# A change to a kernel

A Trainium2 kernel in raw Bass. Each change is traced through the code before it is run; then its result is given, and at the end why.

## The inputs

From the reference program:

~~~python
D_MODEL = 1024
BATCH = 1
SEQ = 1024
DEPTH = 2
SSM_WIDTH = D_MODEL // 2
SSM_GROUP = 16
SSM_GROUPS = SSM_WIDTH // SSM_GROUP
SSM_STATE = 64
DT_MIN = 1e-3
DT_MAX = 1e-1
N_HEADS = 8
QK_NOPE = 64
QK_ROPE = 32
QK_DIM = QK_NOPE + QK_ROPE
V_DIM = 64
Q_LORA = 256
KV_LORA = 128
ROPE_BASE = 10000.0
Q_BLOCK = 128
D_FF = -(-8 * D_MODEL // (3 * 256)) * 256
N_MOD = 6
EPS = 1e-6
IN_SIZES = (SSM_WIDTH, Q_LORA, KV_LORA, QK_ROPE, D_MODEL, D_MODEL)
IN_COLS = SSM_WIDTH + Q_LORA + KV_LORA + QK_ROPE + 2 * D_MODEL
kernel_name = "hybrid_s5_mla_adaln_trunk"
~~~

The reference program's inputs, by name, type and shape:

~~~text
x: float32 [1, 1024, 1024]
c: float32 [1, 1024]
positions: int32 [1, 1024]
w_ada: float32 [2, 1024, 6144]
b_ada: float32 [2, 6144]
norm1_g: float32 [2, 1024]
w_in: float32 [2, 1024, 2976]
ssm_a_re: float32 [2, 32, 64]
ssm_a_im: float32 [2, 32, 64]
ssm_log_dt: float32 [2, 32]
ssm_b_re: float32 [2, 32, 64, 16]
ssm_b_im: float32 [2, 32, 64, 16]
ssm_c_re: float32 [2, 32, 16, 64]
ssm_c_im: float32 [2, 32, 16, 64]
ssm_d: float32 [2, 512]
w_glu: float32 [2, 512, 512]
b_glu: float32 [2, 512]
w_a_out: float32 [2, 512, 1024]
q_norm_g: float32 [2, 256]
w_uq: float32 [2, 256, 768]
kv_norm_g: float32 [2, 128]
w_uk: float32 [2, 128, 512]
w_uv: float32 [2, 128, 512]
w_b_out: float32 [2, 512, 1024]
w_out: float32 [2, 1024, 1024]
norm2_g: float32 [2, 1024]
w_gate: float32 [2, 1024, 2816]
w_up: float32 [2, 1024, 2816]
w_down: float32 [2, 2816, 1024]
final_g: float32 [1024]
~~~

## The kernel

This version passes the check below. Parts that the changes do not touch are left out, as marked.

~~~python
from contextlib import ExitStack
import math
import numpy as np
import concourse.bass as bass
from concourse import mybir
from concourse.alu_op_type import AluOpType as ALU
ACT = mybir.ActivationFunctionType
F32 = mybir.dt.float32
F32R = mybir.dt.float32r
BF16 = mybir.dt.bfloat16
I32 = mybir.dt.int32
P = 128
# ... lines 13 to 27 left out
    def __init__(self, sem, per_layer, before=0):
        self.sem, self.per_layer, self.before = sem, per_layer, before
    def at(self, l, n):
        return l * self.per_layer + (n + self.before)
# ... lines 32 to 48 left out
def column_rows(c, b_ada, norm1_g, norm2_g, b_glu, q_norm_g, kv_norm_g, final_g):
    rows = np.zeros((P, b_ada.shape[0], ROWS), np.float32)
# ... lines 51 to 67 left out
def trunk(nc, x, c, positions, pos_q, row_consts, state_space, rope_const, w_ada, w_in, w_glu, w_a_out, w_uq, w_uk, w_uv,
          w_b_out, w_out, w_gate, w_up, w_down, out):
    DEPTH, _, D = w_ada.shape
    SEQ = x.shape[1]
    KT = D // P
    TT = SEQ // P
    HALF = SEQ // 2
# ... lines 75 to 85 left out
    U_U = 0
# ... lines 87 to 96 left out
    U_FFN = 50
    UNITS = U_FFN + 2
# ... lines 99 to 109 stand in the diff
    assert UNITS % 2 == 0
    xs_dram = nc.dram_tensor("xs_scratch", (P, KT, SEQ), F32, kind="Internal").ap()
# ... lines 112 to 114 left out
    mask_dram = nc.dram_tensor("mask_scratch", (P, TT, SEQ), BF16, kind="Internal").ap()
# ... lines 116 to 119 left out
    with ctx:
# ... lines 121 to 131 left out
        mean_col, eps_col, sgn, nsgn = (columns[:, j:j + 1] for j in range(4))
# ... lines 133 to 138 left out
        a1 = sb("a1", [P, KT])
        a2 = sb("a2", [P, KT])
# ... lines 141 to 175 left out
        x_sb = sb("x_sb", [P, KT, SEQ])
# ... lines 177 to 192 left out
        sq_sum = sb("sq_sum", [P, SEQ])
        place(24)
        sq_ring = sb("sq_ring", [P, 4, HALF])
# ... lines 196 to 198 left out
        rb = sb("rb", [P, SEQ])
# ... lines 200 to 306 left out
        half = sb("half", [P, SEQ])
# ... lines 308 to 312 left out
        ps = ctx.enter_context(nc.psum_tensor("ps", [P, 8, 512], F32))
# ... lines 314 to 316 left out
        def count(name, per_layer, before=0, credit=0):
            counter = Count(ctx.enter_context(nc.semaphore(name)), per_layer, before + credit)
            if credit:
                credits.append((counter, credit))
            return counter
# ... lines 322 to 341 left out
        sq_ready = [count("sq0_ready", 2 * KT), count("sq1_ready", 2 * KT)]
        sq_added = [count("sq0_added", 2 * (KT - 1)), count("sq1_added", 2 * (KT - 1))]
        sq_mm = count("sq_mm", 4)
# ... lines 345 to 351 stand in the diff
        out_half = count("out_half", 2)
        pcol_ready = count("pcol_ready", 1)
# ... lines 354 to 437 left out
        slot_used = [count("slot0_used", 2 * LAST + 1), count("slot1_used", 2 * LAST),
# ... lines 439 to 442 left out
        e_hi = count("e_hi", 16)
        e1_ready = count("e1_ready", 4)
        e_ready = count("e_ready", 12)
# ... lines 446 to 453 left out
        fin_t = count("fin_t", 0)
        out_done = count("out_done", 0)
        def wait(eng, counter, l, n):
            if counter.at(l, n) > 0:
                eng.wait_ge(counter.sem, counter.at(l, n))
# ... lines 459 to 475 left out
        PLAIN = [(lambda t: t, lambda t: t)]
# ... lines 477 to 486 left out
        def block_number(f, name):
            if f == 1:
                return PLAIN_BLOCKS.index(name)
            return 9 * (f - 1) - 3 + (LAST_BLOCKS if f == LAST else BLOCKS).index(name)
        def block_slot(f, name):
# ... lines 492 to 498 stand in the diff
        def block_view(tile, s, j=None):
            view = tile[:, s // 2, (s % 2) * HALF:(s % 2 + 1) * HALF]
            return view if j is None else view[:, j * P:(j + 1) * P]
        def block_hi_part(act, l, f, name, i=0):
            s, r = block_slot(f, name), RAW_SLOT[name]
            if name in SUMS:
                act.wait_ge(block_sum.sem, block_sum.at(l, 4 * (f - 2) + SUMS.index(name) + 1) + 8 * i)
            else:
                act.wait_ge(blocks_loaded[r].sem, blocks_loaded[r].at(l, 16 * f) + 32 * i)
            if f == 1 and name in ("A12", "A22"):
                act.wait_ge(unit_used.sem, unit_used.at(l, U_FFN + 1 + (name == "A22")))
            else:
                act.wait_ge(slot_used[s].sem, slot_used[s].at(l, block_free(f, name)) + SLOT_STEP[s] * i)
            act.activation(block_view(whi, s), blocks[:, r, :], ACT.Copy).then_inc(block_hi.sem, 1)
        def block_lo_part(pool, l, f, name, i=0):
            s, r = block_slot(f, name), RAW_SLOT[name]
            pool.wait_ge(block_hi.sem, block_hi.at(l, block_number(f, name) + 1) + 18 * i)
            pool.tensor_tensor(block_view(wlo, s), blocks[:, r, :], block_view(whi, s).bitcast(F32), ALU.subtract)\
                .then_inc(block_lo.sem, 1)
        def tail_hi_part(act, l, name):
            r, j = RAW_SLOT[name], TAIL_PLACE[name]
            act.wait_ge(blocks_loaded[r].sem, blocks_loaded[r].at(l, 16 * (LAST + name.endswith("END"))))
            act.wait_ge(slot_used[1].sem, slot_used[1].at(l, 2 * LAST - 1))
            act.activation(e1_hi[:, j, :], blocks[:, r, :], ACT.Copy).then_inc(block_hi.sem, 1)
        def tail_lo_part(pool, l, name):
            r, j = RAW_SLOT[name], TAIL_PLACE[name]
            pool.wait_ge(block_hi.sem, block_hi.at(l, block_number(LAST, name) + 1))
            pool.wait_ge(slot_used[0].sem, slot_used[0].at(l, 2 * LAST + 1))
            pool.tensor_tensor(e3_hi[:, j, :], blocks[:, r, :], e1_hi[:, j, :].bitcast(F32), ALU.subtract)\
                .then_inc(block_lo.sem, 1)
        def split_hi(act, l, n, q=0, pieces=PLAIN):
            s = n % 2
            act.wait_ge(raw_loaded[s].sem, raw_loaded[s].at(l, 32 * (n // 2 + 1)) + 32 * q)
            if l and n == 0:
                act.wait_ge(slot_used[1].sem, slot_used[1].at(l - 1, 2 * LAST))
            elif l and n == 1:
                act.wait_ge(slot_used[2].sem, slot_used[2].at(l - 1, 3 * LAST + 1))
# ... lines 536 to 540 left out
        def split_lo(pool, l, n, q=0, pieces=PLAIN):
            s = n % 2
            pool.wait_ge(w_hi_done.sem, w_hi_done.at(l, n + 1) + 2 * q)
            for dst, src in pieces:
                last = pool.tensor_tensor(dst(wlo[:, s, :]), src(raw[:, s, :]), dst(whi[:, s, :].bitcast(F32)),
                                          ALU.subtract)
            last.then_inc(w_lo_done.sem, 1)
# ... lines 548 to 566 left out
        STEPS = 2 * TT * PAIRS
        U_ORDER = ((2, 0), (2, 1), (0, 0), (0, 1), (1, 0), (1, 1), (3, 0), (3, 1))
        U_BANK = ((2, 3), (4, 5), (0, 1), (7, 6))
# ... lines 570 to 575 stand in the diff
            if o == 3:
                return t_late[:, (k + 4) % 8, :]
            return t_ring[:, h_number(o, k) % 4, :]
# ... lines 579 to 599 left out
        def half_cols(t):
            return slice(t * HALF, (t + 1) * HALF)
        def tile_products(pe, s, bank, hi, lo, kts, n_cols=P, col=0, first=True, last=True):
# ... lines 603 to 605 left out
            for wk, xk in kts:
                end = products(pe, [ps[:, bank, :], ps[:, bank + 1, :]], view_h[:, wk, col:col + P],
# ... lines 608 to 883 left out
        def _(pool):
# ... lines 885 to 888 left out
            def add_squares(l, occ, t, k):
                wait(pool, sq_ready[t], l, KT * occ + k + 1)
                if k == 1:
                    wait(pool, sq_mm, l, 2 * occ + t - 1)
                else:
                    wait(pool, sq_added[t], l, (KT - 1) * occ + k - 1)
                total = sq_sum[:, half_cols(t)]
                pool.tensor_tensor(total, sq_ring[:, 2 * t, :] if k == 1 else total, sq_ring[:, 2 * t + k % 2, :],
                                   ALU.add).then_inc(sq_added[t].sem, 1)
            for l in range(DEPTH):
# ... lines 899 to 951 left out
                def head_norm(i, head):
                    rows, n = slice(64 * head, 64 * head + 64), 2 * i + head
# ... lines 954 to 956 left out
                def head_lo(i, head):
                    rows, n = slice(64 * head, 64 * head + 64), 2 * i + head
# ... lines 959 to 1008 left out
                for n in range(KT - 2):
                    split_lo(pool, l, U_OUT + n + 2)
                    if n:
                        for t in range(2):
                            add_squares(l, 1, t, n)
                add_squares(l, 1, 0, KT - 2)
                add_squares(l, 1, 0, KT - 1)
                split_lo(pool, l, U_FFN)
# ... lines 1017 to 1023 stand in the diff
                    pool.tensor_tensor(lo, value, hi.bitcast(F32), ALU.subtract).then_inc(e_ready.sem, 1)
                def unit_lows(f, i=0):
                    for name in BLOCKS[4:]:
                        block_lo_part(pool, l, f, name, i)
                    for name in BLOCKS[:3 if f == LAST - 1 else 4]:
# ... lines 1029 to 1047 stand in the diff
                    for f in (2, 3):
                        unit_lows(f, i)
                unit_lows(LAST - 1)
                for name in LAST_BLOCKS[3:]:
                    if name in TAIL_PLACE:
                        tail_lo_part(pool, l, name)
                    else:
# ... lines 1055 to 1064 stand in the diff
            def mean_squares(l, o):
                occ, half = divmod(o, 2)
                wait(pe, sq_added[half], l, (KT - 1) * (occ + 1))
                for t in range(4 * half, 4 * half + 4):
                    last = pe.matmul(ps[:, 6, t:t + 1], sq_sum[:, t * P:(t + 1) * P], mean_col[:, :],
                                     start=True, stop=True)
                last.then_inc(sq_mm.sem, 1)
            def norm_scale(l, o):
# ... lines 1073 to 1079 stand in the diff
            for half in range(2):
                if half:
                    wait(pe, std_ready, 0, 1)
                for k in range(KT):
                    pe.wait_ge(sq_ready[half].sem, k + 1)
                    for t in range(4):
# ... lines 1086 to 1088 left out
                        if t == 2 and k == KT - 1:
                            last.then_inc(sq_added[half].sem, 1)
                    if k == KT - 1:
                        last.then_inc(sq_mm.sem, 1)
                    elif k:
                        last.then_inc(sq_added[half].sem, 1)
                    if half and k == 3:
                        norm_scale(0, 0)
            for l in range(DEPTH):
# ... lines 1098 to 1111 left out
                for k in range(U_FIRST):
                    wait(pe, h_ready, l, h_number(0, k) + 1)
                    u_products(k, [(ct, 0) for ct in U_TILES])
# ... lines 1115 to 1120 stand in the diff
                    last = u_products(k, [(ct, 1) for ct in U_TILES])
                    if k % 2:
# ... lines 1123 to 1161 left out
                def s5_part(h):
                    b, part = divmod(h - S5_LAG[l], 4)
                    if 0 <= b < 8 and part != 2:
                        (batch_transposes, batch_states, None, batch_outputs)[part](b)
                def half_unit(u, b, half):
                    end = tile_products(pe, u % 2, b, h_hi, h_lo, [(k, k) for k in range(4 * half, 4 * half + 4)],
# ... lines 1168 to 1184 left out
                def latent_squares(side):
                    wait(pe, lat_sq_ready, l, 1 + 2 * side)
                    tiles = LATENTS[side]
                    for a in tiles:
                        for t in range(TT):
                            last = pe.matmul(ps[:, 2 * side, t:t + 1], lat_sq[:, LAT_SQ[a], t * P:(t + 1) * P], mean_col[:, :],
                                             start=(a == tiles[0] and t == 0), stop=(a == tiles[-1]),
                                             skip_group_check=True)
# ... lines 1193 to 1315 left out
                for a in range(2):
                    unit_ready(pe, l, U_GLU + a)
                    for kts in (Y_ORDER[:2], Y_ORDER[2:]) if a == 0 else (Y_ORDER,):
                        if a == 0:
                            wait(pe, y_ready, l, 2 if kts[0] == 0 else 4)
                        for nn in range(2):
                            if 2 * a + nn == 3:
                                wait(pe, o_sum, l, 4 * PAIRS)
                            for k in kts:
                                end = glu_products(a, nn, k)
                            if kts[-1] == Y_ORDER[-1]:
                                end[1].then_inc((glu_mm, unit_used)[nn].sem, 1)
                for t in range(KT):
# ... lines 1329 to 1337 left out
                    for k in range(4):
                        if t == 0:
                            wait(pe, yg_ready, l, k + 1)
                        end = tile_products(pe, j, 4 * j, yg_hi, yg_lo, [(k, k)], first=(k == 0), last=(k == 3))
                    end[1].then_inc(unit_used.sem, 1)
                for n in range(KT - 2):
                    unit_ready(pe, l, U_OUT + n)
                    wait(pe, wo_ev, l, n - 1)
                    for k in range(KT):
                        if n == 0:
                            wait(pe, mg_ready, l, KT if k == KT - 1 else KT - 1)
                        end = tile_products(pe, n % 2, 2 * (n % 2), mg_hi, mg_lo, [(k, k)],
# ... lines 1350 to 1376 left out
                def block_product(f, name, i, banks):
# ... lines 1378 to 1380 left out
                    for j, (x_h, x_l) in enumerate(FACTORS[name]):
# ... lines 1382 to 1384 left out
                        end = pe.matmul(bank, w_l, x_h, start=False, stop=(j == 3), skip_group_check=added)
                    end.then_inc(slot_used[s].sem, 1)
                def down_tiles(f, i, banks, tiles):
                    side = (f - 1) % 2
                    for d in tiles:
# ... lines 1390 to 1397 left out
                        end = products(pe, [ps[:, b, :], ps[:, b + 1, :]], block_view(whi, s, d % 4),
# ... lines 1399 to 1401 left out
                        end[1].then_inc((slot_used[s] if d % 4 == 3 else dn_mm).sem, 1)
                def ffn_unit(f, i=0):
                    up_banks, down_banks = 4 * (f % 2), 4 - 4 * (f % 2)
                    pe.wait_ge(dn_ev.sem, dn_ev.at(l, KT * (f - 2) + 7) + 2 * KT * i)
                    block_product(f, "A11", i, up_banks)
# ... lines 1407 to 1409 left out
                    block_product(f, "S1", i, up_banks)
                    pe.wait_ge(p1_copied.sem, p1_copied.at(l, f - 1) + 2 * i)
# ... lines 1412 to 1422 stand in the diff
                        wait(pe, e_ready, l, 12)
                    pe.wait_ge(c_sum.sem, c_sum.at(l, 5 * (f - 2) + 2) + 10 * i)
                    block_product(f, "A22", i, up_banks)
                    down_tiles(f, i, down_banks, (6, 7))
                    pe.wait_ge(c_sum.sem, c_sum.at(l, 5 * (f - 2) + 3) + 10 * i)
                    block_product(f, "S4", i, up_banks)
                def plain_part(name, t):
                    if t == 0:
                        block_ready(1, name, 0)
                    s, k = PLAIN_SLOT[name], 4 * (name in ("A12", "A22"))
                    bank = ps[:, 4 + t + 2 * (name in ("A21", "A22")), :]
                    for j in range(4):
                        w_h, w_l, cols_ = block_view(whi, s, j), block_view(wlo, s, j), half_cols(t)
                        pe.matmul(bank, w_h, h_hi[:, k + j, cols_], start=k + j == 0, stop=False)
                        pe.matmul(bank, w_h, h_lo[:, k + j, cols_], start=False, stop=False)
                        end = pe.matmul(bank, w_l, h_hi[:, k + j, cols_], start=False, stop=k + j == KT - 1)
# ... lines 1439 to 1453 stand in the diff
                    plain_part("A22", 1)
                def tail_products(half, d, part):
                    j, hid = TAIL_PLACE[f"DN{d // 4}" + ("", "_END")[part]], 1 - LAST % 2 if part == 0 else LAST % 2
                    cols_ = slice((d % 4) * P, (d % 4 + 1) * P)
                    end = products(pe, [ps[:, TAIL_BANK[half][d], :]], e1_hi[:, j, cols_], e3_hi[:, j, cols_],
                                   [(hid_hi[hid][:, half_cols(half)], hid_lo[hid][:, half_cols(half)])],
                                   part == 0, part == 1)[0]
                    if part:
# ... lines 1462 to 1467 stand in the diff
                    block_product(LAST, "A11", 0, 4)
                    pe.wait_ge(dn_ev.sem, dn_ev.at(l, KT * (LAST - 1)))
                    block_product(LAST, "S1", 0, 4)
                    pe.wait_ge(p1_copied.sem, p1_copied.at(l, LAST - 1))
                    block_product(LAST, "A12", 0, 4)
# ... lines 1473 to 1490 left out
                    for d in (4, 5):
                        tail_products(0, d, 1)
                    for d in (6, 7):
                        bank_evicted(d - 6)
                        for part in range(2):
# ... lines 1496 to 1502 stand in the diff
                            bank_evicted(before)
# ... lines 1504 to 1518 stand in the diff
                            unit_ready(pe, l, U_FFN + w_i)
                        wait(pe, h_ready, l, KT * (2 + t) + k + 1)
                        last = tile_half(pe, w_i, 2 * w_i + t, t, h_hi, h_lo, k, k == 0, k == KT - 1)
                        if t and k == 3:
                            last.then_inc(slot_used[2 * w_i].sem, 1)
# ... lines 1524 to 1544 left out
                with pe.Fori(0, (LAST - 3) // 2) as i:
                    for f in (2, 3):
# ... lines 1547 to 1561 stand in the diff
            def copy(dst, src):
                return act.activation(dst, src, ACT.Copy)
# ... lines 1564 to 1568 left out
            def square(l, occ, t, k, tile=None):
                wait(act, sq_added[t], l, (KT - 1) * occ + (max(k - 2, 1) if k >= 2 else 0))
                act.activation(sq_ring[:, 2 * t + k % 2, :], x_sb[:, k if tile is None else tile, half_cols(t)], ACT.Square)\
                    .then_inc(sq_ready[t].sem, 1)
            def norm_std(l, o):
                t = 4 * (o % 2)
                wait(act, sq_mm, l, o + 1)
                act.activation(std[:, 0, t:t + 4], ps[:, 6, t:t + 4], ACT.Sqrt, bias=eps_col[:, :])\
# ... lines 1577 to 1583 stand in the diff
                act.activation(h_hi[:, k, half_cols(o % 2)], t_tile(o, k), ACT.Identity,
                               bias=mod[:, 3 * (o // 2), k:k + 1]).then_inc(h_hi_done.sem, 1)
# ... lines 1586 to 1593 left out
            act.activation(ang_k[:, :], half[:, :], ACT.Sin).then_inc(act_const.sem, 1)
# ... lines 1595 to 1612 left out
            for l in range(DEPTH):
                act.dma_start(xs_dram, x_sb[:, :, :]).then_inc(x_spilled.sem, 16)
# ... lines 1615 to 1669 left out
                def s5_part(h):
                    b, part = divmod(h - S5_LAG[l], 4)
# ... lines 1672 to 1751 left out
                def head_hi(i, head):
                    rows = slice(64 * head, 64 * head + 64)
# ... lines 1754 to 1838 left out
                for part, tiles in enumerate((slice(0, 2), slice(2, KT))):
                    act.dma_start(x_sb[:, tiles, :], xs_dram[:, tiles, :]).then_inc(x_back[part].sem, 16)
                for n in range(KT - 2):
                    split_hi(act, l, U_OUT + n + 2)
                    wait(act, wo_ev, l, n + 1)
                    if n == 0:
                        for part in x_back:
                            wait(act, part, l, 16)
# ... lines 1847 to 1850 left out
                    square(l, 1, 0, n)
# ... lines 1852 to 1858 stand in the diff
                    hidden_hi(l, 2, k)
# ... lines 1860 to 1862 left out
                for k in range(3, 6):
                    hidden_hi(l, 2, k)
# ... lines 1865 to 1871 stand in the diff
                        wait(act, e1_sum, l, j + 1)
# ... lines 1873 to 1881 stand in the diff
                def first_silu(t):
                    if t == 0:
                        wait(act, unit_used, l, U_FFN + 1)
                        wait(act, t_ready, l, 4 * KT)
# ... lines 1886 to 1892 stand in the diff
                    act.wait_ge(hid_mul.sem, hid_mul.at(l, 2 * f + t + 1) + 4 * i)
                    if t == 0 and f >= 2:
                        act.wait_ge(slot_used[3].sem, slot_used[3].at(l, 2 * f - 2) + 4 * i)
                    elif t == 0 and f == 1:
                        wait(act, e_ready, l, 12)
                    copy(hid_hi[f % 2][:, half_cols(t)], s_half[:, t, :]).then_inc(hid_hi_done.sem, 1)
                def gate_silu(f, i, up_banks):
                    act.wait_ge(slot_used[2].sem, slot_used[2].at(l, 3 * f - 1) + 6 * i)
# ... lines 1901 to 1905 left out
                def p1_copy(f, i, up_banks):
                    act.wait_ge(slot_used[0].sem, slot_used[0].at(l, 2 * f) + 4 * i)
                    act.wait_ge(c_sum.sem, c_sum.at(l, 5 * (f - 2)) + 10 * i)
                    copy(c_part[:, 0, :], ps[:, up_banks, :]).then_inc(p1_copied.sem, 1)
# ... lines 1910 to 1932 left out
                block_hi_part(act, l, 1, "A22")
                for j in range(4):
                    e_hi_part(1, j)
# ... lines 1936 to 1952 stand in the diff
                hid_hi_part(1, 1)
                block_hi_part(act, l, 2, "DN0")
# ... lines 1955 to 1958 left out
                ffn_unit(LAST - 1)
# ... lines 1960 to 1998 stand in the diff
                return dve.tensor_tensor(out, value, hi.bitcast(F32), ALU.subtract)
            dve.memset(mean_col[:, :], 1.0 / D).then_inc(dve_const.sem, 1)
            dve.memset(eps_col[:, :], EPS).then_inc(dve_const.sem, 1)
            for rows, v in ((slice(0, 64), -1.0), (slice(64, P), 1.0)):
                dve.memset(sgn[rows, :], v).then_inc(dve_const.sem, 1)
                dve.memset(nsgn[rows, :], -v).then_inc(dve_const.sem, 1)
# ... lines 2005 to 2009 left out
            def ada_product(l, n, m, rows=ada_raw, factors=c_bc):
# ... lines 2011 to 2013 left out
                row_products(mod[:, m, k:k + 1], rows[:, k % 2, :], factors[:, :]).then_inc(ada_used.sem, 1)
# ... lines 2015 to 2061 left out
            for n in range(2 * KT):
# ... lines 2063 to 2067 left out
                if n == 10:
                    dve.wait_ge(std_ready.sem, 1)
# ... lines 2070 to 2072 left out
                if n in (12, 14):
                    t = n // 2 - 6
                    wait(dve, w_hi_done, 0, U_U + t + 1)
# ... lines 2076 to 2083 left out
            def weight_lo(l, n):
                s = n % 2
                wait(dve, w_hi_done, l, n + 1)
                wait(dve, w_lo_done, l, n)
                apart(dve)
                lo_of(wlo[:, s, :], raw[:, s, :], whi[:, s, :]).then_inc(w_lo_done.sem, 1)
            def norm_inverse(l, o):
                t = 4 * (o % 2)
                wait(dve, std_ready, l, o + 1)
# ... lines 2093 to 2103 stand in the diff
                if o < 2 and n + 1 < 2 * KT:
                    hidden_scaled(l, *H_ORDER[n + 1])
                elif o >= 2 and k + 1 < KT:
                    hidden_scaled(l, o, k + 1)
                wait(dve, h_hi_done, l, n + 1)
                dve.scalar_tensor_tensor(h_lo[:, k, cols_], t_tile(o, k), mod[:, 3 * (o // 2), k:k + 1],
                                         h_hi[:, k, cols_].bitcast(F32), ALU.add, ALU.subtract).then_inc(h_ready.sem, 1)
# ... lines 2111 to 2115 left out
            for l in range(DEPTH):
# ... lines 2117 to 2419 left out
                                dve.wait_ge(block_lo.sem, block_lo.at(l, block_number(f - 1, "S1") + 1) + 18 * i)
# ... lines 2421 to 2425 left out
                                dve.wait_ge(block_lo.sem, block_lo.at(l, block_number(f - 1, "S4") + 1) + 18 * i)
# ... lines 2427 to 2433 left out
                            dve.wait_ge(block_lo.sem, block_lo.at(l, block_number(f, "S2") + 1) + 18 * i)
# ... lines 2435 to 2476 left out
                def hid_lo_part(f, t, i=0):
                    dve.wait_ge(hid_hi_done.sem, hid_hi_done.at(l, 2 * f + t + 1) + 4 * i)
                    lo_of(hid_lo[f % 2][:, half_cols(t)], s_half[:, t, :], hid_hi[f % 2][:, half_cols(t)])\
                        .then_inc(hid_ready.sem, 1)
                def down_part(f, banks, tiles, i=0):
                    for d in tiles:
                        if d % 4 < 3:
# ... lines 2484 to 2490 stand in the diff
                        dve.scalar_tensor_tensor(x_sb[:, d, :], pair(banks + 2 * (d % 2)), mod[:, 5, d:d + 1], x_sb[:, d, :],
                                                 ALU.mult, ALU.add).then_inc(dn_ev.sem, 1)
# ... lines 2493 to 2495 left out
                def sum_b(f, i, up_banks):
                    dve.wait_ge(slot_used[2].sem, slot_used[2].at(l, 3 * f) + 6 * i)
                    dve.tensor_tensor(t1, t1, ps[:, up_banks + 1, :], ALU.add).then_inc(c_sum.sem, 1)
                def sum_c_d(f, i, up_banks):
                    dve.wait_ge(slot_used[0].sem, slot_used[0].at(l, 2 * f + 1) + 4 * i)
# ... lines 2501 to 2504 left out
                def up_first(f, i, up_banks):
                    dve.wait_ge(slot_used[1].sem, slot_used[1].at(l, 2 * f) + 4 * i)
# ... lines 2507 to 2509 left out
                def gate_second(f, i, up_banks):
                    dve.wait_ge(slot_used[2].sem, slot_used[2].at(l, 3 * f + 1) + 6 * i)
# ... lines 2512 to 2554 left out
                wait(dve, slot_used[3], l, 2)
# ... lines 2556 to 2562 left out
                def last_down(t, k):
                    n, d = 8 * t + k, k
                    if t and k % 4 == 3:
                        wait(dve, tail_used, l, k // 4 + 1)
                    else:
                        wait(dve, dn_mm, l, 6 * (LAST - 1) + n + 1 - (n > 11))
                    if t == 0:
                        wait(dve, dn_ev, l, KT * (LAST - 2) + d + 1)
                    x_tile = x_sb[:, d, half_cols(t)]
                    dve.scalar_tensor_tensor(x_tile, ps[:, TAIL_BANK[t][k], :], mod[:, 5, d:d + 1], x_tile, ALU.mult, ALU.add)\
                        .then_inc(dn_ev.sem, 1)
                block_sums(LAST, ("S4",))
                dve.wait_ge(slot_used[0].sem, slot_used[0].at(l, 2 * LAST + 1))
# ... lines 2576 to 2578 left out
                dve.wait_ge(slot_used[2].sem, slot_used[2].at(l, 3 * LAST))
# ... lines 2580 to 2585 left out
                for k in range(KT):
                    last_down(0, k)
# ... lines 2588 to 2620 stand in the diff
def kernel(**inputs):
# ... lines 2622 to 2642 left out
    result = run_bass_kernel_spmd(nc, [arrays], core_ids=[0]).results[0]["out"]
    return np.ascontiguousarray(token_order(result).T)[None]
~~~

## The check

Each version is built for the chip and then run in the instruction-level simulator with its race detector on. The run must end, and the outputs must be finite and agree with the reference within bounds. A version can fail by a data race, a semaphore race, a deadlock, NaN or inf, wrong values, a read of memory that it has not written, or a refusal by the build. The simulator fills memory that was never written with NaN and refuses most reads of bytes that still belong to an earlier tile.

## Change 1, to the kernel above

~~~diff
--- before.py
+++ after.py
@@ -99,11 +99,11 @@
     LAST = FT - 1
     BLOCKS = ("A11", "S1", "A12", "DN0", "S3", "A22", "S2", "S4", "DN1")
     PLAIN_BLOCKS = ("A11", "A21", "A12", "A22", "DN0", "DN1")
-    LAST_BLOCKS = ("A11", "S1", "A12", "S3", "A22", "DN0", "S2", "DN0_END", "DN1", "S4", "DN1_END")
+    LAST_BLOCKS = ("A11", "S1", "A12", "S3", "A22", "S2", "DN0", "DN1", "S4", "DN0_END", "DN1_END")
     W_SLOT = {"A11": 0, "S3": 0, "S1": 1, "A22": 1, "A12": 2, "S2": 2, "S4": 2, "DN0": 3, "DN1": 3}
-    PLAIN_SLOT = {"A11": 0, "A12": 1, "A21": 2, "A22": 3, "DN0": 0, "DN1": 1}
+    PLAIN_SLOT = {"A11": 0, "A12": 1, "A21": 2, "A22": 3, "DN0": 0, "DN1": 2}
     TAIL_PLACE = {"DN0": 0, "DN1": 1, "DN0_END": 2, "DN1_END": 3}
-    TAIL_BANK = ((0, 1, 2, 3, 4, 5, 0, 1), (2, 3, 5, 7, 0, 1, 2, 3))
+    TAIL_BANK = ((0, 1, 2, 3, 4, 5, 0, 1), (2, 3, 4, 7, 0, 1, 2, 3))
     RAW_SLOT = {"A11": 0, "A12": 1, "A21": 2, "S3": 2, "A22": 3, "S1": 4, "S2": 5, "S4": 5, "DN0": 6, "DN1": 7,
                 "DN0_END": 6, "DN1_END": 0}
     SUMS = ("S1", "S3", "S2", "S4")
@@ -345,7 +345,7 @@
         std_ready = count("std_ready", 4)
         rstd_ready = count("rstd_ready", 4)
         rb_mm = count("rb_mm", 4)
-        rb_ready = count("rb_ready", 4)
+        rb_ready = count("rb_ready", 2)
         t_ready = count("t_ready", 4 * KT)
         h_hi_done = count("h_hi_done", 4 * KT)
         h_ready = count("h_ready", 4 * KT)
@@ -492,7 +492,7 @@
             return (PLAIN_SLOT if f == 1 else W_SLOT)[name]
         def block_free(f, name):
             if f == 1:
-                return {"A11": 1, "A21": 1, "DN0": 2, "DN1": 1}[name]
+                return {"A11": 1, "A21": 1, "DN0": 2, "DN1": 3}[name]
             return {"A11": 2 * f - 1, "S1": 2 * f - 2, "A12": 3 * f - 2, "DN0": 2 * f - 2, "S3": 2 * f, "A22": 2 * f - 1,
                     "S2": 3 * f - 1, "DN1": 2 * f - 1, "S4": 3 * f}[name]
         SLOT_STEP = (4, 4, 6, 4)
@@ -570,6 +570,8 @@
         U_TILES = (1, 3, 2, 0)
         U_FIRST = 4
         H_ORDER = [(0, k) for k in range(5)] + [(1, k) for k in range(5)] + [(t, k) for k in range(5, KT) for t in range(2)]
+        def rb_bank(l, o):
+            return (5, 4 if l == DEPTH else 5, 4, 5)[o]
         def t_tile(o, k):
             if o == 2:
                 return t_low[:, k, :] if k < 4 else t_up[:, k - 4, :]
@@ -1017,7 +1019,7 @@
                 add_squares(l, 1, 1, KT - 2)
                 add_squares(l, 1, 1, KT - 1)
                 def e_lo_part(m, j):
-                    wait(pool, e_hi, l, 4 * (m - 1) + j + 1)
+                    wait(pool, e_hi, l, 3 * j + m + 3)
                     value, hi, lo = ((t_late[:, j, :], e2_hi[:, j, :], e2_lo[:, j, :]),
                                      (t_late[:, 4 + j, :], e3_hi[:, j, :], e3_lo[:, j, :]),
                                      (t_low[:, j, :], h_hi[:, j, half_cols(1)], h_lo[:, j, half_cols(1)]))[m - 2]
@@ -1029,19 +1031,12 @@
                         block_lo_part(pool, l, f + 1, name, i)
                 for name in PLAIN_BLOCKS[:5]:
                     block_lo_part(pool, l, 1, name)
-                for j in range(3):
-                    e_lo_part(2, j)
-                block_lo_part(pool, l, 1, "DN1")
-                e_lo_part(2, 3)
                 for j in range(4):
-                    e_lo_part(3, j)
-                block_lo_part(pool, l, 2, "A11")
-                for j in range(2):
-                    e_lo_part(4, j)
-                block_lo_part(pool, l, 2, "S1")
-                for j in range(2, 4):
-                    e_lo_part(4, j)
-                for name in ("A12", "DN0"):
+                    for m in (2, 3, 4):
+                        e_lo_part(m, j)
+                    if j == 0:
+                        block_lo_part(pool, l, 1, "DN1")
+                for name in BLOCKS[:4]:
                     block_lo_part(pool, l, 2, name)
                 apart(pool)
                 with pool.Fori(0, (LAST - 3) // 2) as i:
@@ -1055,10 +1050,9 @@
                         block_lo_part(pool, l, LAST, name)
                 for k in range(1, KT):
                     add_squares(l + 1, 0, 0, k)
-                for k in range(1, KT if l + 1 < DEPTH else KT - 1):
-                    if k == 4 and l + 1 < DEPTH:
-                        split_lo(pool, l + 1, U_U)
-                    add_squares(l + 1, 0, 1, k)
+                if l + 1 < DEPTH:
+                    for k in range(1, KT):
+                        add_squares(l + 1, 0, 1, k)
         @block.tensor
         def _(pe):
             pe.wait_ge(pool_const.sem, 2)
@@ -1073,7 +1067,7 @@
                 half = o % 2
                 wait(pe, rstd_ready, l, o + 1)
                 for t in range(4):
-                    last = pe.matmul(ps[:, 4 + half, t * P:(t + 1) * P],
+                    last = pe.matmul(ps[:, rb_bank(l, o), t * P:(t + 1) * P],
                                      rstd[:, 0, 4 * half + t:4 * half + t + 1].broadcast_to([P, P]), ident[:, 0:P],
                                      start=True, stop=True)
                 last.then_inc(rb_mm.sem, 1)
@@ -1115,6 +1109,7 @@
                     if k == 1 and l:
                         mean_squares(l, 1)
                     if k == 2:
+                        wait(pe, rb_ready, l, 1)
                         norm_scale(l, 1)
                 for k in range(U_FIRST):
                     wait(pe, h_ready, l, h_number(1, k) + 1)
@@ -1412,11 +1407,11 @@
                     block_product(f, "A12", i, up_banks)
                     down_tiles(f, i, down_banks, (0, 1))
                     if f == 2:
-                        wait(pe, e_ready, l, 4)
+                        wait(pe, e_ready, l, 10)
                     block_product(f, "S2", i, up_banks)
                     down_tiles(f, i, down_banks, (2, 3))
                     if f == 2:
-                        wait(pe, e_ready, l, 8)
+                        wait(pe, e_ready, l, 11)
                     block_product(f, "S3", i, up_banks)
                     down_tiles(f, i, down_banks, (4, 5))
                     if f == 2:
@@ -1439,15 +1434,15 @@
                     if name == "A22":
                         end.then_inc(slot_used[3].sem, 1)
                     elif t:
-                        end.then_inc(slot_used[s].sem, 3 if name == "A21" else 1)
+                        end.then_inc(slot_used[s].sem, 1 if name == "A11" else 2)
                 def plain_unit():
-                    for name in ("A11", "A12"):
+                    for name in ("A11", "A21"):
                         for t in range(2):
                             plain_part(name, t)
                     down_tiles(1, 0, 0, (0, 1))
-                    plain_part("A21", 0)
+                    plain_part("A12", 0)
                     down_tiles(1, 0, 0, (2, 3))
-                    plain_part("A21", 1)
+                    plain_part("A12", 1)
                     down_tiles(1, 0, 0, (4, 5))
                     plain_part("A22", 0)
                     down_tiles(1, 0, 0, (6, 7))
@@ -1462,6 +1457,19 @@
                         end.then_inc((tail_used if half and d % 4 == 3 else dn_mm).sem, 1)
                 def bank_evicted(n):
                     pe.wait_ge(dn_ev.sem, dn_ev.at(l, KT * (LAST - 1) + n + 1))
+                def final_square(k):
+                    if k == 0:
+                        wait(pe, std_ready, DEPTH, 1)
+                    wait(pe, sq_ready[1], DEPTH, k + 1)
+                    for t in range(4):
+                        last = pe.matmul(ps[:, 6, 4 + t:5 + t], sq_ring[:, 2 + k % 2, t * P:(t + 1) * P], mean_col[:, :],
+                                         start=(k == 0 and t == 0), stop=(k == KT - 1), skip_group_check=True)
+                        if t == 2 and k == KT - 1:
+                            last.then_inc(sq_added[1].sem, 1)
+                    if k == KT - 1:
+                        last.then_inc(sq_mm.sem, 1)
+                    elif k:
+                        last.then_inc(sq_added[1].sem, 1)
                 def last_unit():
                     sums = 5 * (LAST - 2)
                     pe.wait_ge(dn_ev.sem, dn_ev.at(l, KT * (LAST - 2) + 7))
@@ -1496,7 +1504,7 @@
                             tail_products(0, d, part)
                     pe.wait_ge(c_sum.sem, c_sum.at(l, sums + 2))
                     block_product(LAST, "S4", 0, 4)
-                    for d, before in enumerate((2, 3, 5, None, 6, 7)):
+                    for d, before in enumerate((2, 3, 4, None, 6, 7)):
                         if before is None:
                             pe.wait_ge(c_sum.sem, c_sum.at(l, sums + 6))
                         else:
@@ -1504,15 +1512,16 @@
                         tail_products(1, d, 0)
                     mean_squares(l + 1, 0)
                     pe.wait_ge(hid_ready.sem, hid_ready.at(l, 2 * LAST + 2))
-                    for d in range(3):
+                    for d in range(2):
                         tail_products(1, d, 1)
                     norm_scale(l + 1, 0)
-                    for d in range(3, 6):
+                    for d in range(2, KT):
+                        if d > 5:
+                            bank_evicted(d + 2)
+                            tail_products(1, d, 0)
                         tail_products(1, d, 1)
-                    for d in (6, 7):
-                        bank_evicted(d + 2)
-                        for part in range(2):
-                            tail_products(1, d, part)
+                        if d > 2 and l + 1 == DEPTH:
+                            final_square(d - 3)
                 def first_up(w_i, t, ks):
                     for k in ks:
                         if k == 0 and t == 0:
@@ -1547,15 +1556,9 @@
                         ffn_unit(f, i)
                 ffn_unit(LAST - 1)
                 last_unit()
-            wait(pe, sq_added[1], DEPTH, KT - 2)
-            for part in range(2):
-                if part:
-                    wait(pe, sq_ready[1], DEPTH, KT)
-                for t in range(4, TT):
-                    rows = (sq_sum[:, t * P:(t + 1) * P], sq_ring[:, 2 + (KT - 1) % 2, (t - 4) * P:(t - 3) * P])[part]
-                    last = pe.matmul(ps[:, 6, t:t + 1], rows, mean_col[:, :], start=(part == 0 and t == 4),
-                                     stop=(part == 1), skip_group_check=True)
-            last.then_inc(sq_mm.sem, 1)
+                if l + 1 == DEPTH:
+                    for k in range(5, KT):
+                        final_square(k)
             norm_scale(DEPTH, 1)
         @block.scalar
         def _(act):
@@ -1577,7 +1580,7 @@
                     .then_inc(std_ready.sem, 1)
             def norm_rows(l, o):
                 wait(act, rb_mm, l, o + 1)
-                copy(rb[:, half_cols(o % 2)], ps[:, 4 + o % 2, :]).then_inc(rb_ready.sem, 1)
+                copy(rb[:, half_cols(o)], ps[:, rb_bank(l, o), :]).then_inc(rb_ready.sem, 1)
             def hidden_hi(l, o, k):
                 n = h_number(o, k)
                 wait(act, t_ready, l, n + 1)
@@ -1852,7 +1855,6 @@
                 table(ACT.Sqrt)
                 norm_std(l, 2)
                 split_hi(act, l, U_FFN)
-                norm_rows(l, 2)
                 wait(act, wo_ev, l, KT + 1)
                 square(l, 1, 1, KT - 2)
                 for k in range(3):
@@ -1865,7 +1867,6 @@
                 norm_std(l, 3)
                 for k in range(6, KT):
                     hidden_hi(l, 2, k)
-                norm_rows(l, 3)
                 table(ACT.Silu)
                 def e_hi_part(m, j):
                     if m == 1:
@@ -1873,9 +1874,9 @@
                     elif m == 2:
                         wait(act, e_sum, l, 3 * j + 3)
                     elif m == 3:
-                        wait(act, e_ready, l, j + 1)
+                        wait(act, e_ready, l, 3 * j + 1)
                     elif j == 0:
-                        wait(act, slot_used[2], l, 4)
+                        wait(act, slot_used[2], l, 3)
                     value, hi = ((t_low[:, j, :], e1_hi[:, j, :]), (t_late[:, j, :], e2_hi[:, j, :]),
                                  (t_late[:, 4 + j, :], e3_hi[:, j, :]), (t_low[:, j, :], h_hi[:, j, half_cols(1)]))[m - 1]
                     copy(hi, value).then_inc(e_hi.sem, 1)
@@ -1886,7 +1887,7 @@
                     act.activation(s_half[:, t, :], ps[:, t, :], ACT.Silu).then_inc(silu_done.sem, 1)
                 def plain_silu(t):
                     if t == 0:
-                        wait(act, slot_used[1], l, 1)
+                        wait(act, slot_used[1], l, 2)
                     wait(act, hid_ready, l, t + 1)
                     act.activation(s_half[:, t, :], ps[:, 4 + t, :], ACT.Silu).then_inc(silu_done.sem, 1)
                 def hid_hi_part(f, t, i=0):
@@ -1936,17 +1937,14 @@
                 for t in range(2):
                     hid_hi_part(0, t)
                 block_hi_part(act, l, 1, "DN0")
-                for j in range(3):
-                    e_hi_part(2, j)
-                block_hi_part(act, l, 1, "DN1")
-                e_hi_part(2, 3)
                 for j in range(4):
-                    e_hi_part(3, j)
+                    for m in (2, 3, 4):
+                        e_hi_part(m, j)
+                    if j == 0:
+                        block_hi_part(act, l, 1, "DN1")
                 for t in range(2):
                     plain_silu(t)
                 block_hi_part(act, l, 2, "A11")
-                for j in range(4):
-                    e_hi_part(4, j)
                 block_hi_part(act, l, 2, "S1")
                 hid_hi_part(1, 0)
                 block_hi_part(act, l, 2, "A12")
@@ -1960,39 +1958,41 @@
                 p1_copy(LAST, 0, 4)
                 for name in ("S3", "A22"):
                     block_hi_part(act, l, LAST, name)
-                tail_hi_part(act, l, "DN0")
                 block_hi_part(act, l, LAST, "S2")
                 gate_silu(LAST, 0, 4)
-                for name in ("DN0_END", "DN1"):
+                for name in ("DN0", "DN1"):
                     tail_hi_part(act, l, name)
                 block_hi_part(act, l, LAST, "S4")
-                tail_hi_part(act, l, "DN1_END")
+                for name in ("DN0_END", "DN1_END"):
+                    tail_hi_part(act, l, name)
                 hid_hi_part(LAST, 0)
                 def last_square(t, k):
                     wait(act, dn_ev, l, KT * (LAST - 1 + t) + k + 1)
                     square(l + 1, 0, t, k)
-                for k in range(6):
+                for k in range(KT - 1):
                     last_square(0, k)
                 second_silu(LAST, 0)
-                last_square(0, 6)
                 hid_hi_part(LAST, 1)
-                last_square(0, 7)
+                last_square(0, KT - 1)
                 table(ACT.Sqrt)
                 norm_std(l + 1, 0)
-                for k in range(4):
-                    last_square(1, k)
                 if l + 1 < DEPTH:
+                    last_square(1, 0)
+                    norm_rows(l + 1, 0)
                     split_hi(act, l + 1, U_U)
-                last_square(1, 4)
-                norm_rows(l + 1, 0)
-                for k in range(3):
-                    if l + 1 < DEPTH:
+                    last_square(1, 1)
+                    for k in range(2):
                         hidden_hi(l + 1, 0, k)
-                    last_square(1, 5 + k)
-                if l + 1 < DEPTH:
+                        last_square(1, 2 + k)
+                    last_square(1, 4)
+                    hidden_hi(l + 1, 0, 2)
+                    for k in range(5, KT):
+                        last_square(1, k)
                     split_hi(act, l + 1, U_U + 1)
+                else:
+                    for k in range(KT):
+                        last_square(1, k)
             norm_std(DEPTH, 1)
-            norm_rows(DEPTH, 1)
         @block.vector
         def _(dve):
             def lo_of(out, value, hi):
@@ -2093,11 +2093,14 @@
                 dve.reciprocal(rstd[:, 0, t:t + 4], std[:, 0, t:t + 4]).then_inc(rstd_ready.sem, 1)
             def hidden_scaled(l, o, k):
                 cols_, n = half_cols(o % 2), h_number(o, k)
-                if k == 0:
+                row = ps[:, rb_bank(l, o), :] if o >= 2 or (o, k) == (0, 0) else rb[:, cols_]
+                if (o, k) in ((0, 1), (1, 0)):
                     wait(dve, rb_ready, l, o + 1)
+                elif k == 0:
+                    wait(dve, rb_mm, l, o + 1)
                 if o < 2:
                     wait(dve, h_ready, l, n - 3)
-                dve.scalar_tensor_tensor(t_tile(o, k), x_sb[:, k, cols_], (a1, a2)[o // 2][:, k:k + 1], rb[:, cols_],
+                dve.scalar_tensor_tensor(t_tile(o, k), x_sb[:, k, cols_], (a1, a2)[o // 2][:, k:k + 1], row,
                                          ALU.mult, ALU.mult).then_inc(t_ready.sem, 1)
             def hidden_lo(l, o, k):
                 cols_, n = half_cols(o % 2), h_number(o, k)
@@ -2484,7 +2487,7 @@
                             dve.wait_ge(dn_mm.sem, dn_mm.at(l, 6 * (f - 1) + d - d // 4 + 1) + 12 * i)
                         elif f == 1:
                             s = PLAIN_SLOT["DN1" if d == 7 else "DN0"]
-                            dve.wait_ge(slot_used[s].sem, slot_used[s].at(l, 3 - s))
+                            dve.wait_ge(slot_used[s].sem, slot_used[s].at(l, 3 + s // 2))
                         else:
                             dve.wait_ge(slot_used[3].sem, slot_used[3].at(l, 2 * (f - 1) + d // 4 + 1) + 4 * i)
                         dve.wait_ge(dn_ev.sem, dn_ev.at(l, KT * (f - 2) + d + 1) + 2 * KT * i)
@@ -2588,33 +2591,36 @@
                 gate_second(LAST, 0, 4)
                 hid_product(LAST, 1, t3)
                 hid_lo_part(LAST, 1)
+                norm_inverse(l + 1, 0)
                 for k in range(2):
                     last_down(1, k)
-                norm_inverse(l + 1, 0)
-                for k in range(2, 4):
-                    last_down(1, k)
-                last_down(1, 4)
                 if l + 1 < DEPTH:
                     wait(dve, a1_ready, l + 1, 0)
                     hidden_scaled(l + 1, 0, 0)
-                last_down(1, 5)
-                if l + 1 < DEPTH:
+                    for k in (2, 3):
+                        last_down(1, k)
                     hidden_lo(l + 1, 0, 0)
-                last_down(1, 6)
-                if l + 1 < DEPTH:
+                    weight_lo(l + 1, U_U)
+                    last_down(1, 4)
                     hidden_lo(l + 1, 0, 1)
-                last_down(1, 7)
+                    for k in (5, 6, 7):
+                        last_down(1, k)
             def result(t, k):
                 cols_ = half_cols(t)
                 dve.scalar_tensor_tensor(fin[:, k, cols_], x_sb[:, k, cols_], cols[:, 0, ROW_FG + k:ROW_FG + k + 1],
-                                         rb[:, cols_], ALU.mult, ALU.mult).then_inc(fin_t.sem, 1)
-            wait(dve, rb_ready, DEPTH, 1)
-            for k in range(5):
+                                         ps[:, rb_bank(DEPTH, t), :], ALU.mult, ALU.mult).then_inc(fin_t.sem, 1)
+            for k in range(2, 6):
+                last_down(1, k)
+            wait(dve, rb_mm, DEPTH, 1)
+            for k in (6, 7):
+                result(0, k - 6)
+                last_down(1, k)
+            for k in range(2, 6):
                 result(0, k)
             norm_inverse(DEPTH, 1)
-            for k in range(5, KT):
+            for k in range(6, KT):
                 result(0, k)
-            wait(dve, rb_ready, DEPTH, 2)
+            wait(dve, rb_mm, DEPTH, 2)
             for k in range(KT):
                 result(1, k)
 WEIGHTS = ("w_ada", "w_in", "w_glu", "w_a_out", "w_uq", "w_uk", "w_uv", "w_b_out", "w_out", "w_gate", "w_up", "w_down")
~~~

### Trace

1. Hunks in order.
- LAST_BLOCKS reordered; plain "DN1" moves from slot 1 to 2; TAIL_BANK[1][2] from 5 to 4.
- rb_ready falls to 2 per layer.
- block_free(1,"DN1") becomes 3.
- New rb_bank: banks 5, 5 (4 at l = DEPTH), 4, 5.
- Pool: e_lo_part waits `3*j+m+3`, order j-major; `split_lo(l+1, U_U)` removed; add_squares(DEPTH,0,1,k) removed.
- PE: norm_scale writes rb_bank; a wait on rb_ready before norm_scale(l,1); e_ready waits 10, 11; A12 and A21 swapped in plain_unit, both add 2; final_square accumulates in bank 6, columns 4 to 7; last_unit reordered.
- ACT: norm_rows for o = 2, 3 and (DEPTH,1) removed; e_hi_part j-major; tail order and last squares reordered.
- DVE: hidden_scaled and result read PSUM; the f = 1 slot wait becomes `3 + s // 2`; weight_lo(l+1,U_U) added; last_down(1,2..7) of the last layer moved past the loop.

2. e_hi and e_ready. Four m = 1 copies come first, so e_hi_part(m,j) is number 4+3j+(m-2)+1 = 3j+m+3, from 5 to 16, as Pool waits. e_ready of (m,j) is 3j+m-1; the last of m = 2, 3, 4 gives 10, 11, 12, which the PE waits. ACT's m = 3 wait `3*j+1` is the (2,j) low part. Do they cycle? e_hi(4,0) waits slot_used[2] >= 3, reached in step 3 before any e_ready wait of the PE.

3. slot_used in layer terms. Slot 2: first_up gives 1 (`slot_used[2 * w_i]`); A21 adds 2, giving 3; down tile 7 (DN1, slot 2) gives 4. A12 of f = 2 waits 3f-2 = 4, DN1 waits 3, DVE waits 3+2//2 = 4. Slot 1: A12 adds 2; plain_silu and S1 (2f-2) wait 2. Slot 0: 1, A11 gives 2, tile 3 gives 3; DVE waits 3+0. Totals are unchanged from before (slot 1: 2, slot 2: 4). ACT issues DN1's high part after e_hi(4,0), ahead of plain_silu(0), so PE's tiles (4,5) are not starved.

4. Can e_hi_part(4,j) overwrite h_hi[:, 0:4, half 1] too early? Its readers A11 and A21 (k = 0) both precede the increment to 3; the skill's page "TensorE: Matmul & The Clock Gate" states that matmuls complete in program order. A12 and A22 read k = 4 to 7 only. Its source t_low was last written by e_sum lines that are left out. Bank groups stay whole: A11 starts and A12 stops banks 4, 5; A21 and A22 banks 6, 7.

5. Tail blocks, LAST_BLOCKS indices. ACT issues S3, A22, S2, DN0, DN1, S4, DN0_END, DN1_END, matching the tuple, and Pool walks `LAST_BLOCKS[3:]`. DN0_END shares raw slot 6 with DN0 and follows it; the loads are left out. tail_hi_part("DN0") waits slot_used[1] >= 2·LAST-1, met by S1.

6. rb_ready. Per layer norm_rows runs for o = 0 (tail of the previous layer) and o = 1 (call left out): 2. norm_rows(DEPTH,0) now sits under `l + 1 < DEPTH`, and nothing waits at DEPTH. Layer 0's prologue calls are left out.

7. Bank 5 for norm_scale(l+1,0). Earlier use: tail (0,5), evicted by last_down(0,5), dn_ev offset 6. PE has run bank_evicted(7), offset 8, before it. TAIL_BANK[1] no longer contains 5, and tile (1,2) in bank 4 waits bank_evicted(4). The write is ordered.

8. Two engines now read bank 5: ACT's norm_rows(l+1,0) and DVE's hidden_scaled(l+1,0,0), each waiting only rb_mm. The skill's page "PSUM — Partial Sum Buffer" states that a ScalarE read with a VectorE read of one bank collides on the chip. Are they ordered by chains? DVE: last_down(1,0), last_down(1,1), then hidden_scaled, with `wait(dve, h_ready, l, n - 3)` on an older count. ACT: last_square(1,0) waits last_down(1,0), then norm_rows. No chain links the two reads; they can overlap. Both are reads, so no write is unordered, but the bank rule is met.

9. norm_scale(l,1) overwrites bank 5. `wait(pe, rb_ready, l, 1)` covers ACT's copy. DVE's read at (0,0) is covered by `wait(pe, h_ready, l, h_number(0,k)+1)` at k = 0, since h_ready follows h_hi_done, which follows t_ready. In layer 0, norm_scale(0,0) now writes bank 5 during the prologue; the prologue's other PSUM uses are left out. U_BANK includes (4,5), and the u_products into bank 5 must follow norm_rows(l,1); rb_ready 2 gates h(1,0), but the bank choice lines are left out.

10. o = 2, 3. DVE reads bank 4 eight times for o = 2 and bank 5 for o = 3, one PSUM input each, which is legal. Next writer of banks 4, 5 is plain A11, after first_up consumed h_ready up to KT·4, so all reads are complete. first_up itself writes banks 0 to 3.

11. final_square, DEPTH = 2. Start on k = 0, t = 0 clears bank 6's bits; t = 1..3 overwrite; later k add. It waits std_ready(DEPTH,1), so ACT's read of columns 0 to 3 is done. mean_squares(DEPTH,0) precedes it. sq_added[1] increments: k = 1..6 and one at k = 7, 7 in all. square k = 2 waits 1 (final_square(1), so slot 2 was read by k = 0); k = 3 waits 1; k = 7 waits 5. Square k = 0, 1 overwrite ring slots 2, 3 after waiting 14·2, all Pool adds.

12. Deadlock in the last tail? PE: tail(1,3), final_square(0) needs std_ready and square(1,0), which needs last_down(1,0). DVE runs norm_inverse(DEPTH,0) first; it needs norm_std, which needs mean_squares, issued before PE's hid_ready wait. hid_lo_part(LAST,1) precedes it. ACT issues hid_hi_part(LAST,1) after squares 0..6 and last_square(0,7) after it; PE's mean_squares needs square 7, which needs no later PE work. final_square(d-3) needs last_down(1,d-3), from an earlier tile. d = 6 needs last_down(1,0). For layer 0, DVE's hidden_lo(1,0,0) needs rb_ready and hidden_hi(1,0,0); ACT reaches these after last_square(1,1), available. last_square(1,2) follows; DVE did it before. weight_lo needs split_hi, issued earlier. hidden_lo(1,0,1) needs hidden_hi(1,0,1), after last_square(1,2). The chain runs through.

13. weight_lo writes wlo slot 0 after w_hi_done and w_lo_done n = 0, the previous layer's total; the lines for unit 1's low part are left out.

14. Results. After the loop l = 1. result(0,k) reads bank 5 after rb_mm; norm_scale(DEPTH,1) writes bank 4, last read by last_down(1,2), before norm_inverse(DEPTH,1) on DVE and chained through squares. fin now is written before last_down(1,6); its placement is left out. x_sb read by result(1,7) was written by last_down(1,7), ordered through sq_ready, sq_mm and rb_mm.

15. Weighing. Counts, slots and banks close on printed lines, and no wait cycle appears. The open point is step 8, two unordered reads of bank 5 from ACT and DVE, possible on some schedules, not certain. The riskiest new write, norm_scale into bank 5, is closed by bank_evicted(7) and `wait(pe, rb_ready, l, 1)`. Because the check counts a PSUM bank conflict as a race and nothing orders those two reads, the forecast leans to a race report at bank 5.

Verdict before the run: it fails with a data race (chance of passing: 42 in 100).

### Result

The version failed with a data race.

~~~text
PsumBankConflict: PSUM bank conflict (core 0): DVE READ(ps) and the earlier Activation READ(ps) both use PSUM bank 5, partitions 0-31, and nothing orders them: the earlier instruction is Activation instruction #22 and engine DVE is only synchronized with Activation instructions through #19.
Prior Instruction I-13994 : ACT Activation wait:S[rb_mm]>=1 out=[dt.float32@rb_93_set:[[1024, 128], [1, 512]]] in=[dt.float32@ps_set+2560:[[4096, 128], [1, 512]], 0, 1, 0] func=ActivationFunctionType.Copy  update:S[rb_ready]++1
Current Instruction I-17295 : DVE TensorScalarPtr wait:S[rb_mm]>=1 out=[dt.float32@t_ring_92_set:[[2048, 128], [1, 512]]] in=[dt.float32@x_sb_80_set:[[8192, 128], [1, 512]], dt.float32@a1_57_set:[[8, 128], [1, 1]], dt.float32@ps_set+2560:[[4096, 128], [1, 512]]] op0=AluOpType.mult reverse0=False op1=AluOpType.mult reverse1=False apply_transpose=False is_tensor_scalar_addr=False is_scalar_tensor_tensor=True is_tensor_tensor_scan=False negate_second_output=False  update:S[t_ready]++1
~~~

## Trying a fix

Step 8 found it. Activation I-13994, the copy in `norm_rows`, and DVE I-17295, `hidden_scaled` at (0, 0), both wait only `rb_mm` >= 1 and read bank 5. DVE must wait for `rb_ready` and read `rb`; this also mends the next layer's call.

~~~diff
--- before.py
+++ after.py
@@ -2094,6 +2094,6 @@
             def hidden_scaled(l, o, k):
                 cols_, n = half_cols(o % 2), h_number(o, k)
-                row = ps[:, rb_bank(l, o), :] if o >= 2 or (o, k) == (0, 0) else rb[:, cols_]
-                if (o, k) in ((0, 1), (1, 0)):
+                row = ps[:, rb_bank(l, o), :] if o >= 2 else rb[:, cols_]
+                if o < 2 and k == 0:
                     wait(dve, rb_ready, l, o + 1)
                 elif k == 0:
~~~

For `o` below 2, only Activation now reads the PSUM row, and DVE reads `rb` after that copy. `norm_rows(l + 1, 0)` needs only `last_down(1, 0)`, which DVE issues before waiting, so no wait cycle arises. For `o` of 2 and 3 and in `result`, DVE is the row's only reader. No count changes. The remaining risk is a second fault hidden by the first, in the reordered FFN and tail or in left-out lines. Chance of passing: 82 in 100.

The patched version passed the check.

The run confirms the cure: for `o < 2` ACT alone reads the row in PSUM. It was not run on a chip. The patch gives up the change's direct PSUM read at `(0, 0)`, so that product again follows ACT's copy. "DVE must wait for `rb_ready` and read `rb`" is too strong: the wait alone would order the two reads. "Needs only `last_down(1, 0)`" leaves out a wait: `norm_rows(l + 1, 0)` also waits `rb_mm`, and so needs `norm_inverse(l + 1, 0)`. DVE issues that before the wait too, so there is still no cycle.

## Why change 1 failed

The rule that decides comes from the Trainium skill, "PSUM — Partial Sum Buffer": two engines must not access one bank and quadrant at once, a ScalarE read with a VectorE read included. Before the change DVE read `rb` after `rb_ready`, so ACT was the only engine that read this row from PSUM.

A chip would be harmed whenever the reads overlap: that page reports a collision error and wrong data for colliding readers (not run here).

The trace in hindsight. Step 8 decided it. It traced the pair at the layer boundary (`l+1`); the report puts the first hit in layer 0, whose prologue calls step 6 marked as left out. The result settles step 15's doubt "possible on some schedules, not certain": the checker counts read against read and reports the missing order itself.

Step 11 is false in "14·2, all Pool adds": of the 28 increments of `sq_added[1]`, Pool gives 21 and the PE's prologue gives 7. The wait still closes.

Step 12 is false in that ACT reaches both after `last_square(1,1)`: `norm_rows(l + 1, 0)`, which raises `rb_ready`, stands before that square, and only `hidden_hi` follows it. The chain still runs through.

Steps 4, 5, 6, 9, 13 and 14 rested partly on left-out lines. The patched version passed, so the check found no second fault behind this one.

To carry over. When a change moves a read from an SBUF copy to the PSUM bank itself, list every other engine that reads or writes the same quadrants of that bank, and check that the waits order each such access against the new read; two waits on the same matmul semaphore do not order the two readers.
